# A change to a kernel

A Trainium2 kernel in raw Bass. Each change is traced through the code before it is run; then its result is given, and at the end why.

## The inputs

From the reference program:

~~~python
D_MODEL = 1024
BATCH = 1
SEQ = 512
DEPTH = 1
MLA_HEADS = 8
MLA_NOPE = 64
MLA_ROPE = 32
MLA_V = 64
MLA_Q_LORA = 512
MLA_KV_LORA = 256
DIL_HEADS = 8
DIL_HEAD_DIM = 64
DIL_PATTERNS = ((128, 1), (512, 4), (2048, 16))
DIL_WIDTH = DIL_HEADS * DIL_HEAD_DIM
MIX_WIDTH = MLA_HEADS * MLA_V + DIL_WIDTH
IN_COLS = MLA_Q_LORA + MLA_KV_LORA + MLA_ROPE + 3 * DIL_WIDTH
SPLITS = (MLA_Q_LORA,
          MLA_Q_LORA + MLA_KV_LORA,
          MLA_Q_LORA + MLA_KV_LORA + MLA_ROPE,
          MLA_Q_LORA + MLA_KV_LORA + MLA_ROPE + DIL_WIDTH,
          MLA_Q_LORA + MLA_KV_LORA + MLA_ROPE + 2 * DIL_WIDTH)
D_FF = 2816
CONV_WIDTH = 3
ROPE_THETA = 10000.0
EPS = 1e-6
Q_BLOCK = 128
NEG_INF = -1e30
DEPTH_2 = 2
MIX_WIDTH_2 = D_MODEL
DA_WIDTH = MIX_WIDTH_2 // 2
SC_WIDTH = MIX_WIDTH_2 // 4
LRU_WIDTH = MIX_WIDTH_2 - DA_WIDTH - SC_WIDTH
DA_HEAD_DIM = 64
DA_HEADS = DA_WIDTH // (2 * DA_HEAD_DIM)
NUM_BUCKETS = 32
MAX_DISTANCE = 128
SUBLN_EPS = 1e-5
SC_KERNEL = 3
def setup_inputs(seed=0):
    out = dict(first_inputs(seed))
    for name, value in second_inputs(seed + 1).items():
        if name != "x":
            out[name + "_2"] = value
    return out
def setup_inputs(seed=0):
    import zlib
    import numpy as np
    out = dict(_drawn_inputs(seed))
    spreads = {}
    factors = {'g_mix_norm': 5.883,
     'g_q_lat': 8.0,
     'g_kv_lat': 3.434,
     'g_mla_q_nope': 8.0,
     'g_mla_q_pe': 8.0,
     'g_mla_k_nope': 8.0,
     'g_mla_k_pe': 8.0,
     'g_dil_q': 8.0,
     'g_dil_k': 8.0,
     'b_conv': 4.054,
     'ffn1_norm_2': 4.244,
     'lam_k1_2': 5.199,
     'lam_k2_2': 8.0,
     'subln_gain_2': 20.081,
     'lru_conv_b_2': 113.392,
     'lru_ba_2': 200.0,
     'lru_bx_2': 200.0,
     'ffn2_norm_2': 6.284,
     'final_norm_2': 20.871,
     'lru_wa_2': 28.008,
     'lru_lambda_2': 25.312,
     'lru_conv_w_2': 8.0,
     'lru_wx_2': 8.0}
    for name, (base, spread) in spreads.items():
        noise = np.random.default_rng([zlib.crc32(name.encode()), seed]).standard_normal(out[name].shape)
        drawn = base * np.exp(spread * noise) if base else spread * noise
        out[name] = __import__('jax').numpy.asarray(drawn.astype(out[name].dtype))
    for name, factor in factors.items():
        out[name] = (out[name] * factor).astype(out[name].dtype)
    return out
~~~

## The kernel

This version passes the check below. Parts that the changes do not touch are left out, as marked.

~~~python
from contextlib import ExitStack
import math
import numpy as np
import concourse.bass as bass
from concourse import mybir
from concourse.alu_op_type import AluOpType as ALU
ACT = mybir.ActivationFunctionType
F32 = mybir.dt.float32
F32R = mybir.dt.float32r
I32 = mybir.dt.int32
P = 128
S = 512
D = 1024
DT = D // P
# ... lines 15 to 42 left out
UNIT = {name: n for n, name in enumerate(UNITS)}
# ... lines 44 to 56 left out
AT = {name: v for v, name in enumerate(STREAM)}
# ... lines 58 to 67 left out
STORED = {name: v for v, name in enumerate(stored_order())}
U_ALL = len(STORED)
def column_plan():
    at, n = {}, 0
    for name, w in (("c", 8), ("b_ada", 48), ("g_mix", 8), ("g_q_lat", 4), ("g_kv_lat", 2), ("g_q", 1),
                    ("g_k", 1), ("g_dq", 1), ("g_dk", 1), ("g_ffn", 8), ("w_conv0", 44), ("w_conv1", 44),
                    ("w_conv2", 44), ("b_conv", 44), ("final", 8), ("ffn1_0", 8), ("freq_dil", 1), ("freq_mla", 1)):
        at[name] = n
# ... lines 76 to 78 left out
    at, n = {}, 0
# ... lines 80 to 82 left out
        at[name] = n
        n += w
    return at, n
COL, NCOL = column_plan()
LCOL, NLCOL = layer_plan()
CONST = {name: n * P for n, name in enumerate(("ident", "ones", "perm64", "permq"))}
QAT = {3: (0, 0, 0), 2: (1, 0, 512), 0: (1, 384, 896), 1: (2, 0, 1024)}
KAT = {0: (0, 0, 0), 1: (1, 0, 512), 3: (1, 384, 896), 2: (2, 0, 1024)}
Q_ORDER = (3, 2, 0, 1)
MAP_AT = {(0, 3): (0, 0), (1, 3): (1, 0), (0, 1): (2, 0),
          (0, 2): (0, 0), (1, 1): (2, 0), (1, 2): (1, 0), (0, 0): (0, 384), (1, 0): (1, 384)}
MAP_STEP = (((0, 3), (1, 3), (0, 1)), ((0, 2), (1, 1), (1, 2), (0, 0), (1, 0)))
MAP_ROWS = {(0, 0): ((3, 1), slice(1, 4, 2)), (0, 1): ((3,), slice(3, 4)), (1, 0): ((2, 0), slice(0, 3, 2)), (1, 1): ((1, 2, 0), slice(0, 3))}
TWO_AT = {(0, 3): (0, 0), (1, 3): (1, 0), (0, 1): (2, 0), (1, 1): (5, 0),
          (0, 2): (0, 0), (1, 2): (1, 0), (0, 0): (0, 384), (1, 0): (1, 384)}
# ... lines 98 to 103 stand in the diff
C3 = TWO_PI - C1 - C2
MAGIC = 1.5 * 2 ** 23
LOG_EXP = "natural_log_exp_and_others"
SUB_EPS = 1e-5
class Signals:
    def __init__(self, nc, ctx):
        self.nc, self.ctx = nc, ctx
        self.sems, self.count, self.value, self.built = {}, {}, {}, False
    def inc(self, kind, *step, by=1):
        if kind not in self.sems:
            self.sems[kind] = self.ctx.enter_context(self.nc.semaphore("s_" + kind))
        self.count[kind] = self.count.get(kind, 0) + by
        if self.built:
            assert self.value[step] == (kind, self.count[kind]), (kind, step)
        else:
            assert step not in self.value, step
            self.value[step] = (kind, self.count[kind])
        return self.sems[kind], by
    def land(self, kind, *step):
        return self.inc(kind, *step, by=16)
    def at(self, *step):
        if not self.built:
            return None, 0
        kind, v = self.value[step]
        return self.sems[kind], v
# ... lines 129 to 133 left out
def build(nc, wstream, ada_in, x_in, pos_in, cols_in, layer_in, const_in, strip_in, bucket_in, rel_in, lru_in, y_out):
    scratch = nc.dram_tensor("bias_by_distance", (8, 640), F32, kind="Internal").ap()
    strips_dram = nc.dram_tensor("bias_strips", (8, P, S), F32, kind="Internal").ap()
    with ExitStack() as ctx:
        sig = Signals(nc, ctx)
        inc, land, at = sig.inc, sig.land, sig.at
# ... lines 140 to 172 left out
        sq = [place(f"sq{s}", [P, S]) for s in range(2)]
        sum_hi, sum_lo = (place(name, [P, S], F32R, at_sq + n * S * 4) for n, name in enumerate(("sum_hi", "sum_lo")))
# ... lines 175 to 177 left out
        rstd = place("rstd", [P, S])
        stat = [place(f"stat{s}", [P, 16]) for s in range(4)]
        ps = ctx.enter_context(nc.psum_tensor("ps", [P, 8, S], F32))
# ... lines 181 to 191 left out
        sin_dil, cos_dq, cos_dk = (region(name, 29 + n, [P, S]) for n, name in enumerate(("sin_dil", "cos_dq", "cos_dk")))
        strip_row = region("strip_row", 32, [P, S])
        kv_hi, kv_lo = region("kv_hi", 33, [P, 2, S], F32R), region("kv_lo", 35, [P, 2, S], F32R)
        angles = [region("angle_dil", 34, [P, S]), region("angle_mla", 35, [P, S])]
        pos_i, rel = region("pos_i", 36, [1, S], I32), region("rel", 33, [32, 8])
        sin_mla, cos_q, cos_k = (region(name, 37 + n, [P, S]) for n, name in enumerate(("sin_mla", "cos_q", "cos_k")))
        onehot, dist = region("onehot", 38, [32, 2 * 640]), region("dist", 25, [8, 640])
        E = [region(f"E{s}", 33 + 2.5 * s, [P, PACKED]) for s in range(2)]
        PT, vtok = region("PT", 38, [P, PACKED]), region("vtok", 40.5, [P, 4, P])
        E_pair = {p: E if p % 2 else [region(f"EX{p}{e}", 24 + 2.5 * e, [P, PACKED]) for e in range(2)] for p in range(4, 8)}
        PT_pair = (PT, region("PT_odd", 29, [P, PACKED]))
        seed_of = {"q": region("seed_q", 40, [P, S]), "kv": rstd, "z": region("seed_z", 21, [P, S])}
        r_of = {"q": region("r_q", 40, [P, S], F32R), "kv": place("r_kv", [P, S], F32R, at_rstd), "z": region("r_z", 21, [P, S], F32R)}
        rows, rows_4 = region("rows", 41.5, [P, 16 * 64], F32R), region("rows_4", 24, [P, 9 * 32], F32R)
        otok1, newton = region("otok1", 8, [P, S]), region("newton", 23, [P, S])
# ... lines 207 to 212 stand in the diff
            return up_hi if u == N_UP else whi[u % 2]
        def lo_of(u):
            return up_lo if u == N_UP else wlo[u % 2]
        def by_heads(w):
            return w[:].rearrange("p b n -> p (b n)").rearrange("p (k e n) -> p k e n", k=2, e=2)
        def of_heads(w):
            return w[:].rearrange("p b n -> p (b n)").rearrange("p (k h e d) -> p k h e d", k=2, h=8, e=2)
        SEL_Z, SEL_P, SEL_PE, SEL_LQ, SEL_LKV, ROW_R, ROW_ONE = 0, 34, 66, 98, 130, 162, 178
        QUARTER = {"pe": 2} | {("qp", j): j for j in range(2)} | {(kind, j): j for kind in ("qn", "kn") for j in range(4)} | {("z", j): j % 4 for j in range(8)}
        STATS_AFTER = {("qn", 0): ("pe", ("qn", 0)), ("qp", 0): (("qn", 1), ("qp", 0)), ("qn", 3): (("qn", 2), ("qn", 3)), ("qp", 1): (("qp", 1),),
                       ("kn", 1): (("kn", 0), ("kn", 1)), ("kn", 3): (("kn", 2), ("kn", 3))}
        TURN_GAIN = own[:, 4:6]
        TOKEN_RMS = own[:, 12:16]
        KV_EPS, Q_EPS, LOW_ROW = own[:, 1:2], own[:, 2:3], own[:, 6:7]
        def acc(a):
            return (sq if a >= 20 else tmp[2:4])[BY_DVE.index(a) % 2]
# ... lines 229 to 245 left out
        def C(name, w=P):
            return const[:, CONST[name]:CONST[name] + w]
        def col(name, j=0):
            return cols[:, COL[name] + j:COL[name] + j + 1]
        def lcol(l, name, j=0):
            return lc[l][:, LCOL[name] + j:LCOL[name] + j + 1]
        def bank(b, m=P, n=S, lo=0):
            return ps[lo:lo + m, b, 0:n]
# ... lines 254 to 258 left out
        SQUARES = (sq[0], sq[1], tmp[2], tmp[3])
        def ffn_scale(f, j):
            return mod[:, 40 + j:41 + j] if f == "c" else 0.5
        def ffn_gain(f, j):
            if f == "c":
                return col("ffn1_0", j)
# ... lines 265 to 298 left out
        def pe_program(pe):
# ... lines 300 to 310 left out
                        hi, lo = parts(kt)
                        ins = mm3(bank(banks[m]), u % 2, kt * 2 + m, P, hi, lo, kt == order[0], kt == order[-1], (hi_of(u), lo_of(u)))
                ins.then_inc(*inc("unit", "unit", u))
            def a_parts(kt):
                return ahi[:, kt, :], alo[:, kt, :]
            def total(b, key):
                pe.matmul(bank(b), C("ones"), rstd[:], start=True, stop=True).then_inc(*inc("total", "total", key))
            def total_halves(b, key):
                pe.wait_ge(*at("ones_r"))
                pe.wait_ge(*at("sum_lo", key))
                pe.matmul(bank(b), ones_r[:], sum_hi[:], start=True, stop=False)
                pe.matmul(bank(b), ones_r[:], sum_lo[:], start=False, stop=True).then_inc(*inc("total", "total", key))
# ... lines 323 to 328 stand in the diff
            def ada_rows(a):
                k = EARLY.index(a)
                pe.wait_ge(*at("early", a))
                if k >= 2:
                    pe.wait_ge(*at("ada_copy", EARLY[k - 2]))
                for kt in range(DT):
                    g = 32 * (kt % 4)
                    ins = pe.matmul(ps[g:g + 32, ROW_BANK[k % 2], 0:2 * P], c32[:, kt, :], early[:, a, 2 * kt:2 * kt + 2, :].rearrange("p b n -> p (b n)"),
                                    start=(kt < 4), stop=(kt >= 4))
                ins.then_inc(*inc("ada_rows", "ada_rows", a))
            def ada_columns(a):
                k = EARLY.index(a)
                pe.wait_ge(*at("ada_copy", a))
# ... lines 342 to 346 left out
            def warm(n):
                for _ in range(n):
                    pe.matmul(bank(7), C("ones"), x[:, 0, :], start=True, stop=True)
# ... lines 350 to 357 left out
            def ada_sums(a, b):
                pe.wait_ge(*at("ada_sum", a))
                for m in range(2):
                    ins = pe.transpose(ps[:, b, P * m:P * (m + 1)], acc(a)[:, P * m:P * (m + 1)], C("ident"))
# ... lines 362 to 365 left out
            pe.matmul(bank(1), C("ones")[0:1, :], tmp[1][0:1, :], start=True, stop=True).then_inc(*inc("pos", "pos"))
            ada_rows(4)
            pe.wait_ge(*at("x_added", DT - 1))
            total(3, "x")
# ... lines 370 to 394 left out
            for l in range(LAYERS):
                pe.wait_ge(*at("lam_products", l))
                ins = pe.matmul(ps[:, 1, 2 * l:2 * l + 2], C("ones")[0:64, :], lsmall[l][0:64, 0:2], start=True, stop=True)
# ... lines 398 to 404 left out
            def lat_sum(kind, j):
                pe.wait_ge(*at("lat_sq", kind, j))
                b, w = (3, SEL_LQ) if kind == "q" else (2, SEL_LKV)
                for g in range(4):
                    ins = pe.matmul(ps[32 * g:32 * g + 32, b, :], sel[:, w:w + 32], sq[j % 2][:], start=(j == 0), stop=False)
# ... lines 410 to 412 left out
            pe.wait_ge(*at("rstd", "x"))
# ... lines 414 to 421 left out
            def product(t):
# ... lines 423 to 446 left out
                for n, (wh, wl, hi, lo) in enumerate(blocks):
# ... lines 448 to 451 left out
            def statistics(*tiles):
# ... lines 453 to 456 left out
                for t in tiles:
# ... lines 458 to 460 left out
                    pe.matmul(ps[g:g + 32, b, :], sel[0:k, w:w + 32], sq[NORMED.index(t) % 2][0:k, :], start=first, stop=last).then_inc(*inc("stat", "stat", t))
# ... lines 462 to 472 left out
            def scale(t, b, *free):
                for step in free:
                    pe.wait_ge(*at(*step))
                if t == "rms":
                    pe.wait_ge(*at("r", "kv"))
                    for j in range(4):
                        ins = pe.matmul(ps[:, b, j:j + 1], r_of["kv"][:, P * j:P * (j + 1)].bitcast(F32), rows[:, 512:513].bitcast(F32), start=True, stop=True)
                elif t == "pe":
                    pe.wait_ge(*at("r", "q"))
                    ins = pe.matmul(bank(b, 96), rows_4[:, 192:288], r_of["q"][:], start=True, stop=True)
                elif t[0] == "qn":
                    ins = pe.matmul(bank(b), rows[:, P * t[1]:P * t[1] + P], r_of["q"][:], start=True, stop=True)
                elif t[0] == "qp":
                    ins = pe.matmul(bank(b), rows_4[:, P * t[1]:P * t[1] + P], r_of["q"][:], start=True, stop=True)
                elif t[0] == "kn":
                    pe.wait_ge(*at("r", "kv"))
                    ins = pe.matmul(bank(b), rows[:, P * t[1]:P * t[1] + P], r_of["kv"][:], start=True, stop=True)
                else:
                    pe.wait_ge(*at("r", "z"))
                    ins = pe.matmul(bank(b), rows[:, P * t[1]:P * t[1] + P], r_of["z"][:], start=True, stop=True)
                ins.then_inc(*inc("scale", "scale", t))
# ... lines 494 to 518 left out
            def head_values(h, *free):
# ... lines 520 to 525 left out
                for j in range(4):
                    ins = pe.transpose(ps[:, 4, P * j:P * (j + 1)], src[:, P * j:P * (j + 1)], C("ident"))
                ins.then_inc(*inc("values", "values", h))
            def head_turn(h, banks):
                maps = E[h % 2] if h < 8 else E_pair[h // 2][h % 2]
                pe.wait_ge(*(at("exp", h) if h < 8 else at("norm", h)))
                for b in banks:
# ... lines 533 to 538 left out
                    for j in range(4):
                        if KAT[j][0] == b:
                            for i in range(j, 4):
                                src, to = QAT[i][2] + P * j, KAT[j][1] + P * (i - j)
                                ins = pe.transpose(ps[:, (3, 4, 3)[b], to:to + P], maps[:, src:src + P], C("ident"))
# ... lines 544 to 568 left out
            def pair_features(p):
                pe.wait_ge(*at("otok", p))
                for i in range(4):
                    ins = pe.transpose(ps[:, 5, P * i:P * (i + 1)], otok1[:, P * i:P * (i + 1)], C("ident"))
# ... lines 573 to 587 left out
            for n, t in enumerate(PROJECTED):
# ... lines 589 to 740 left out
            def feed_forward(f, a_key, before, root):
                for i in range(HALF):
# ... lines 743 to 751 left out
                    if i == 0 and root:
# ... lines 753 to 784 left out
            def layer(l):
# ... lines 786 to 794 left out
                def quarter(n):
# ... lines 796 to 799 left out
                    if n == 0:
                        pe.wait_ge(*at("rstd", f"in2{l}"))
# ... lines 802 to 825 left out
                def values(h, *free):
# ... lines 827 to 829 left out
                    for j in range(4):
                        ins = pe.transpose(ps[:, 4, P * j:P * (j + 1)], z2[:, 8 + h, P * j:P * (j + 1)], C("ident"))
                    ins.then_inc(*inc("values", "values2", l, h))
                def turn(h, banks, *free):
                    for step in free:
                        pe.wait_ge(*at(*step))
                    for b in banks:
                        pe.wait_ge(*(at("turned2", l, h, 0) if b == 2 else at("prob2", l, h)))
                        for j in range(4):
                            if KAT[j][0] == b:
                                for i in range(j, 4):
                                    src, to = QAT[i][2] + P * j, KAT[j][1] + P * (i - j)
                                    ins = pe.transpose(ps[:, (3, 4, 3)[b], to:to + P], EE[h % 2][0][:, src:src + P], C("ident"))
# ... lines 843 to 856 left out
                def features(h):
                    pe.wait_ge(*at("otok", l, h))
                    for i in range(4):
                        ins = pe.transpose(ps[:, 5, P * i:P * (i + 1)], otok[:, P * i:P * (i + 1)], C("ident"))
# ... lines 861 to 968 left out
            total_last("end", "x_21")
        def act_program(act):
# ... lines 971 to 977 left out
            def root(b, key):
                if key != "x":
                    act.preload_act_table_set(LOG_EXP)
                act.wait_ge(*at("total", key))
                act.activation(rstd[:], bank(b), ACT.Ln, bias=EPS if key == "x" else 0.0, scale=1.0 / D).then_inc(*inc("total_read", "mean_log", key))
                act.wait_ge(*at("mean_log", key))
                act.activation(rstd[:], rstd[:], ACT.Exp, scale=-0.5).then_inc(*inc("total_read", "total_read", key))
            def halves(key):
                if key == "10":
                    act.activation(ones_r[:], C("ones"), ACT.Copy).then_inc(*inc("ones_r", "ones_r"))
                act.wait_ge(*at("added", key, DT - 1))
                act.activation(sum_hi[:], rstd[:], ACT.Copy).then_inc(*inc("sum_hi", "sum_hi", key))
            def residual(name, gain, sum_key, banks_done, j0=0):
                for m in range(2 if gain else 0):
                    j = j0 + m
                    act.wait_ge(*at(name, j))
                    if gain:
                        if j == 0 and banks_done:
                            act.wait_ge(*at(*banks_done))
# ... lines 997 to 1002 stand in the diff
            def unscaled(j):
                act.wait_ge(*at("x_wo", j))
                act.wait_ge(*at("gain", 1))
                if j == 4:
                    act.wait_ge(*at("unit", N_WO + 3))
                act.activation(ahi[:, j, :], x[:, j, :], ACT.Copy, scale=gcol[:, 8 + j:9 + j]).then_inc(*inc("a_hi", "a_hi", "conv0", j))
            def modulated(key, g, sh):
                for j in range(DT):
                    if j == 6:
                        act.wait_ge(*at("sh_mm"))
                        act.activation(FIRST_SHIFT, ps[:, 4, 0:2], ACT.Copy).then_inc(*inc("first_shift", "first_shift"))
# ... lines 1014 to 1018 left out
            act.dma_start(cols[:], cols_in).then_inc(*land("d_cols", "cols"))
            act.dma_start(pos_i[:], pos_in).then_inc(*land("d_pos", "pos_i"))
            act.dma_start(const[:, 0:2 * P], const_in[:, 0:2 * P]).then_inc(*land("d_const", "const"))
            act.dma_start(const[:, 2 * P:4 * P], const_in[:, 4 * P:6 * P]).then_inc(*land("d_perm", "perm"))
            for l in range(LAYERS):
                act.dma_start(lc[l][:], layer_in[l]).then_inc(*land("d_lc", "lc", l))
            act.dma_start(rel[:], rel_in).then_inc(*land("d_hot", "rel"))
            act.dma_start(onehot[:], bucket_in[0:32, 0:1280]).then_inc(*land("d_hot", "onehot"))
# ... lines 1027 to 1031 left out
            act.preload_act_table_set(LOG_EXP)
            def own_gain(n, i):
                name, lo, w = (("g_q", 0, 64), ("g_q", 64, 32), ("g_k", 0, 64), ("freq_mla", 64, 32))[n]
                return act.activation(gains[w * i:w * i + w, n:n + 1], col(name)[lo:lo + w], ACT.Copy)
            OWN_GAIN = ((3, 0), (3, 2), (1, 0), (1, 2), (0, 0), (2, 0))
            for j in range(2, DT):
# ... lines 1038 to 1041 left out
                act.activation(SQUARES[j % 4][:], x[:, j, :], ACT.Square).then_inc(*inc("x_sq", "x_sq", "x", j))
# ... lines 1043 to 1051 left out
            def split_half(u, e):
                act.wait_ge(*at("raw", AT[UNITS[u]]))
                w = slice(8 * e, 8 * e + 8)
# ... lines 1055 to 1060 left out
            root(3, "x")
# ... lines 1062 to 1084 left out
            act.dma_start(strip_row[:], strip_in[0]).then_inc(*land("d_strip", "strip", 0))
            for l in range(LAYERS):
                act.dma_start(bd[l][:], lru_in[l]).then_inc(*land("d_bd", "bd", l))
            for l in range(LAYERS):
# ... lines 1089 to 1092 left out
                act.activation(a[:, 8:10], a[:, 8:10], ACT.Exp, scale=-1.0).then_inc(*inc("decay_act", "decay_e", l))
            act.wait_ge(*at("lam_sum"))
            for l in range(LAYERS):
                ins = act.activation(lsmall[l][:, 2:4], ps[:, 1, 2 * l:2 * l + 2], ACT.Exp)
            ins.then_inc(*inc("decay_act", "lam_exp"))
            for l in range(LAYERS):
                a = lsmall[l]
                act.wait_ge(*at("decay_1", l))
                act.activation(a[:, 12:14], a[:, 10:12], ACT.Ln).then_inc(*inc("decay_act", "decay_ln", l))
            act.wait_ge(*at("perm"))
            for name, by, gain in (("k", "permq", "g_k"),):
                act.activation(turn_by[name][:], C(by), ACT.Copy, scale=col(gain))
            act.wait_ge(*at("own_clear"))
            act.activation(tmp[3][:, 0:64].rearrange("p (g n) -> p g n", g=4), C("ident").rearrange("p (g n) -> p g n", g=4)[:, :, 16:32], ACT.Copy, scale=-1.0,
                           accum_out=LOW_ROW).then_inc(*inc("low_row", "low_row"))
            act.wait_ge(*at("turn_clear"))
            for i in range(4):
                ins = act.activation(turn_by["q"][32 * i:32 * i + 32, 32 * i:32 * i + 32], C("permq")[64:96, 64:96], ACT.Copy, scale=col("g_q")[64:96])
            ins.then_inc(*inc("turn_by", "turn_by"))
            def latent(kind, j, b, hi, gain, u=None):
                if u is not None:
                    act.wait_ge(*at("unit", u))
                act.activation(hi[:, j, :], bank(b), ACT.Copy, scale=col(gain, j)).then_inc(*inc("lat_hi", "lat_hi", kind, j))
                if j >= 2 or kind == "kv":
                    act.wait_ge(*at("lat_sum", "q", j - 2 if kind == "q" else j + 2))
                act.activation(sq[j % 2][:], bank(b), ACT.Square).then_inc(*inc("lat_sq", "lat_sq", kind, j))
# ... lines 1119 to 1121 left out
            for n, (cos, sin) in enumerate(((cos_dq, sin_dil), (cos_q, sin_mla))):
# ... lines 1123 to 1130 left out
            def split_queries(g):
# ... lines 1132 to 1134 left out
                for n, (a, b, lo, w) in enumerate(QUERY_PARTS):
# ... lines 1136 to 1140 left out
            act.preload_act_table_set(LOG_EXP)
            def squares(t, rows, b):
# ... lines 1143 to 1147 left out
                act.activation(sq[n % 2][0:rows, :], bank(b, rows), ACT.Square).then_inc(*inc("tile", "tile", t))
# ... lines 1149 to 1165 left out
            def z_move(j, b, quarters=range(4)):
# ... lines 1167 to 1171 left out
                for r in quarters:
                    w, to = slice(32 * r, 32 * r + 32), 32 * (r ^ 1)
# ... lines 1174 to 1180 left out
            def head_seed(kind, b, bias):
# ... lines 1182 to 1184 left out
                act.activation(out[:], bank(b), ACT.Ln, bias=bias).then_inc(*inc("head_seed", "head_log", kind))
                act.wait_ge(*at("head_log", kind))
                act.activation(out[:], out[:], ACT.Exp, scale=-0.5).then_inc(*inc("head_seed", "head_seed", kind))
# ... lines 1188 to 1209 left out
            def head_exp(h):
                act.wait_ge(*at("top", h))
                st, e = stat[h % 2], E[h % 2]
                for i in Q_ORDER:
                    w = slice(QAT[i][2], QAT[i][2] + P * (i + 1))
                    ins = act.activation(e[:, w], e[:, w], ACT.Exp, bias=st[:, 4 + i:5 + i], accum_out=st[:, 8 + i:9 + i])
# ... lines 1216 to 1242 left out
            def pair_exp(p, step):
                act.wait_ge(*at("pair_top", p, step))
                for e in range(2):
                    st, maps = stat_pair(p, e), E_pair[p][e]
                    for i in MAP_ROWS[step, e][0]:
                        w = slice(QAT[i][2], QAT[i][2] + P * (i + 1))
                        ins = act.activation(maps[:, w], maps[:, w], ACT.Exp, bias=st[:, 4 + i:5 + i], accum_out=st[:, 8 + i:9 + i])
# ... lines 1250 to 1312 left out
            root(6, "wo")
# ... lines 1314 to 1316 left out
            def convolved(f, i, m, off):
# ... lines 1318 to 1330 left out
                act.activation(tmp[b][:], first_gate[m][:] if i == 0 and off == 0 else bank(b), ACT.Identity, bias=col("b_conv", j), scale=col("w_conv2", j))\
                    .then_inc(*inc("conv_1", "conv_1", f, i, off, m))
            def feed_forward(f, sum_key, gain, root_key=None):
                for i in range(HALF):
# ... lines 1335 to 1339 left out
                    if i == 0 and root_key:
                        root(6, root_key)
# ... lines 1342 to 1356 left out
                for c in range(4):
# ... lines 1358 to 1361 left out
                    residual("x_" + f, gain, sum_key, None, 2 * c)
            feed_forward("c", "10", lambda j: ffn_gain("c", j))
            def layer(l):
# ... lines 1365 to 1368 left out
                root(6, f"in2{l}")
                act.preload_act_table_set(LOG_EXP)
# ... lines 1371 to 1377 left out
                def exp(h, step):
                    act.wait_ge(*at("top2", l, h, step))
                    for m in range(2):
                        st, e = stat[2 * (h % 2) + m], EE[h % 2][m]
                        for i in TWO_ROWS[step][0]:
                            w = slice(QAT[i][2], QAT[i][2] + P * (i + 1))
                            ins = act.activation(e[:, w], e[:, w], ACT.Exp, bias=st[:, 4 + i:5 + i], accum_out=st[:, 8 + i:9 + i])
# ... lines 1385 to 1397 left out
                def sub_square(h):
# ... lines 1399 to 1401 left out
                    for i in range(4):
                        ins = act.activation(sq[0][:, P * i:P * (i + 1)], ps[:, 5, P * i:P * (i + 1)], ACT.Square, accum_out=tiny(h, SUM)[:, i:i + 1])
                    ins.then_inc(*inc("sub_sq", "sub_sq", l, h))
                def sub_seed(h):
                    act.wait_ge(*at("sub_mean", l, h))
                    act.activation(tiny(h, LOG), tiny(h, MEAN), ACT.Ln, scale=1.0 / P).then_inc(*inc("sub_seed", "sub_log", l, h))
                    act.wait_ge(*at("sub_log", l, h))
                    act.activation(tiny(h, SEED), tiny(h, LOG), ACT.Exp, scale=-0.5).then_inc(*inc("sub_seed", "sub_seed", l, h))
# ... lines 1410 to 1421 left out
                def lru_gates(f):
# ... lines 1423 to 1430 left out
                    act.preload_act_table_set(LOG_EXP)
                    act.activation(W[3][:], W[1][:], ACT.Exp, scale=nsp).then_inc(*inc("tanh", "tanh", l, f))
                def lru_sqrt(f):
# ... lines 1434 to 1436 left out
                    act.preload_act_table_set(LOG_EXP)
# ... lines 1438 to 1499 left out
                act.preload_act_table_set(LOG_EXP)
                sub_square(3)
                sub_seed(3)
                split(k + 12)
                head_out(3)
                split(k + 13)
                split(k + 14)
                for c in range(4):
                    residual(f"x_wout{l}", lambda j: lcol(l, "ffn2", j), f"2{l}", None, 2 * c)
                    if c in (1, 3):
                        split(k + 15 + c // 2)
                if l + 1 < LAYERS:
                    feed_forward(f"2{l}", f"1{l + 1}", lambda j: ffn_gain(f"2{l}", j), f"2{l}")
                else:
# ... lines 1514 to 1520 stand in the diff
                r = AT[UNITS[u]] % 2
                dve.tensor_tensor(lo_of(u)[:], raw[r][:], hi_of(u)[:].bitcast(F32), ALU.subtract).then_inc(*inc("lo_dve", "lo", u))
            def root(key):
                dve.wait_ge(*at("total_read", key))
                if key == "x":
                    dve.tensor_scalar(sq[0][:], bank(3), -0.5 / D, -0.5e-6, ALU.mult, ALU.add).then_inc(*inc("rstd", "mean", key))
                    dve.tensor_tensor(sq[1][:], rstd[:], rstd[:], ALU.mult).then_inc(*inc("rstd", "seed_2", key))
                    dve.wait_ge(*at("seed_2", key))
                    dve.tensor_tensor(sq[1][:], sq[1][:], sq[0][:], ALU.mult).then_inc(*inc("rstd", "seed_m", key))
                    dve.wait_ge(*at("seed_m", key))
                    dve.scalar_tensor_tensor(rstd[:], sq[1][:], 1.5, rstd[:], ALU.add, ALU.mult).then_inc(*inc("rstd", "rstd", key))
                    return
                if key not in ("wo", "end"):
                    dve.wait_ge(*at("added", key, DT - 1))
                dve.tensor_tensor(sq[1][:], rstd[:], rstd[:], ALU.mult).then_inc(*inc("rstd", "seed_2", key))
                dve.wait_ge(*at("seed_2", key))
                dve.scalar_tensor_tensor(sq[1][:], bank(6), -0.5 / D, sq[1][:], ALU.mult, ALU.mult).then_inc(*inc("rstd", "seed_m", key))
                dve.wait_ge(*at("seed_m", key))
                dve.scalar_tensor_tensor(rstd[:], sq[1][:], 1.5, rstd[:], ALU.add, ALU.mult).then_inc(*inc("rstd", "rstd", key))
            def halves(key):
                dve.wait_ge(*at("sum_hi", key))
                dve.tensor_tensor(sum_lo[:], rstd[:], sum_hi[:].bitcast(F32), ALU.subtract).then_inc(*inc("sum_lo", "sum_lo", key))
            def clear(key):
                dve.memset(rstd[:], D * 1e-6 / P).then_inc(*inc("clear", "clear", key))
            def add_square(key, j):
                dve.wait_ge(*at("x_sq", key, j))
                dve.wait_ge(*(at("added", key, j - 1) if j else at("clear", key)))
                dve.tensor_tensor(rstd[:], rstd[:], sq[j % 2][:], ALU.add).then_inc(*inc("added", "added", key, j))
            def residual(step, name, scale, gain, sum_key, j0):
                dve.wait_ge(*at(*step))
                if sum_key == "end" and j0 == DT - 2:
                    j = DT - 2
# ... lines 1553 to 1560 stand in the diff
                        .then_inc(*inc("x", name, j0 + m))
                if gain:
                    for m in range(2):
                        j = j0 + m
                        dve.wait_ge(*at("a_hi", sum_key, j))
                        dve.scalar_tensor_tensor(alo[:, j, :], x[:, j, :], gain(j), ahi[:, j, :].bitcast(F32), ALU.mult, ALU.subtract)\
                            .then_inc(*inc("a", "a", sum_key, j))
                for m in range(2):
                    add_square(sum_key, j0 + m)
            def modulated(key, root_key, n_gain, g, sh):
                dve.wait_ge(*at("rstd", root_key))
                dve.wait_ge(*at("gain", n_gain))
                for j in range(DT + 1):
                    if j < DT:
                        if j >= 4:
                            dve.wait_ge(*at("a", key, j - 4))
                        dve.scalar_tensor_tensor(tmp[j % 4][:], x[:, j, :], gcol[:, g + j:g + j + 1], rstd[:], ALU.mult, ALU.mult)\
# ... lines 1578 to 1622 left out
            def first_scaled(j):
                dve.wait_ge(*at("gain0", j // 2))
                dve.wait_ge(*(at("a", "first", j - 4) if j >= 4 else at("rstd", "x")))
                dve.scalar_tensor_tensor(tmp[j % 4][:], x[:, j, :], gcol[:, j:j + 1], rstd[:], ALU.mult, ALU.mult)\
# ... lines 1627 to 1631 left out
            def x_added(j):
                dve.wait_ge(*at("x_sq", "x", j))
                if j == 1:
                    dve.tensor_tensor(rstd[:], SQUARES[0][:], SQUARES[1][:], ALU.add).then_inc(*inc("x_added", "x_added", j))
                else:
                    dve.wait_ge(*at("x_added", j - 1))
                    dve.tensor_tensor(rstd[:], rstd[:], SQUARES[j % 4][:], ALU.add).then_inc(*inc("x_added", "x_added", j))
            def split_half(u, e):
                dve.wait_ge(*at(*(("hi", u) if e else ("hi_half", u))))
                w = slice(8 * e, 8 * e + 8)
# ... lines 1642 to 1644 left out
            for j in range(2):
                dve.tensor_tensor(SQUARES[j][:], x[:, j, :], x[:, j, :], ALU.mult).then_inc(*inc("x_sq_dve", "x_sq", "x", j))
            dve.wait_ge(*at("x_sq", "x", 0))
# ... lines 1648 to 1651 left out
            for n, f in enumerate((col("freq_dil"), gains[:, 3:4])):
# ... lines 1653 to 1655 left out
            root("x")
# ... lines 1657 to 1702 left out
            def latent(kind, j, b, hi, lo, gain):
                dve.wait_ge(*at("lat_sq", kind, j))
                dve.scalar_tensor_tensor(lo[:, j, :], bank(b), col(gain, j), hi[:, j, :].bitcast(F32), ALU.mult, ALU.subtract)\
                    .then_inc(*inc("lat_lo", "lat_lo", kind, j))
            def angle(n):
# ... lines 1708 to 1714 left out
                for i, c in enumerate((C1, C2, C3)):
# ... lines 1716 to 1726 left out
            for n, (cos, other, g, g_other) in enumerate(((cos_dq, cos_dk, col("g_dq"), col("g_dk")), (cos_q, cos_k, gains[:, 1:2], col("g_k")))):
# ... lines 1728 to 1731 left out
            def split_queries(g):
                u = N_QB + g
                for n, (a, b, lo, w) in enumerate(QUERY_PARTS):
# ... lines 1735 to 1792 left out
            def head(t, b):
                dve.wait_ge(*at("scale", t))
                tile, rows, _, _, _ = source(t)
                if t[0] in ("qn", "kn"):
# ... lines 1797 to 1799 left out
                    for e in range(2):
                        w = slice(64 * e, 64 * e + 64)
# ... lines 1802 to 1875 left out
            def pair_norm(p):
                for e in range(2):
# ... lines 1878 to 1881 left out
                    for i in Q_ORDER:
                        w = slice(QAT[i][2], QAT[i][2] + P * (i + 1))
# ... lines 1884 to 1997 left out
            root("wo")
            modulated("conv", "wo", 1, 8, 24)
            def convolve(f, i, off):
                for d, w in ((1, "w_conv1"), (2, "w_conv0")):
                    for m in range(2):
                        j, b = 2 * i + m + off * FT, 2 * off + m
                        dve.wait_ge(*(at("conv_1", f, i, off, m) if d == 1 else at("conv_2", f, i, off, m)))
                        dve.scalar_tensor_tensor(tmp[b][:, d:], first_gate[m][:, 0:S - d] if i == 0 and off == 0 else bank(b, n=S - d), col(w, j), tmp[b][:, d:], ALU.mult, ALU.add)\
                            .then_inc(*(inc("conv", "conv_2", f, i, off, m) if d == 1 else
                                        inc("conv", "up_out" if off else "gate_out", f, i, m)))
            def feed_forward(f, sum_key, root_key=None):
                for i in range(HALF):
# ... lines 2010 to 2012 left out
                    if f == "c":
                        if i in (2, 4, 6, 8):
                            ada_acc(19 + i // 2)
                        if i == 0:
                            dve.wait_ge(*at("unit", g))
                            for m in range(2):
                                dve.tensor_tensor(first_gate[m][:], bank(m), rstd[:], ALU.mult).then_inc(*inc("first_gate", "first_gate", m))
# ... lines 2020 to 2029 left out
                    else:
                        if i == 0:
                            if root_key:
                                root(root_key)
                        split(g + 2)
                        dve.wait_ge(*at("unit", g))
                        if i == 0:
                            dve.wait_ge(*at("rstd", root_key))
                        for m in range(2):
                            if i > 0:
                                dve.wait_ge(*at("hidden", f, 2 * i - 2 + m))
                            dve.tensor_tensor(tmp[m][:], bank(m), rstd[:], ALU.mult).then_inc(*inc("gate_out", "gate_out", f, i, m))
# ... lines 2042 to 2054 left out
                clear(sum_key)
                if f == "c":
                    dve.wait_ge(*at("mod", U_ADA - 1))
                for c in range(4):
# ... lines 2059 to 2062 left out
                    residual(("unit", u) if u < len(UNITS) - 1 else ("end_mm",), "x_" + f, lambda j: ffn_scale(f, j), None if sum_key == "end" else (lambda j: ffn_gain(f, j)), sum_key, 2 * c)
            feed_forward("c", "10")
            def layer(l):
                feed_forward(f"1{l}", f"in2{l}", f"1{l}")
                k = UNIT[f"in2{l}", IN2_ORDER[0]]
                def z_out(t):
# ... lines 2069 to 2073 left out
                    dve.tensor_tensor(z2[:, t, :], bank(2 * n + m if n < 2 else 6 + m), rstd[:], ALU.mult).then_inc(*inc("z2", "z2", l, t))
# ... lines 2075 to 2094 left out
                def prob(h):
# ... lines 2096 to 2106 left out
                    for i in Q_ORDER:
                        w = slice(QAT[i][2], QAT[i][2] + P * (i + 1))
# ... lines 2109 to 2183 left out
                root(f"in2{l}")
                dve.wait_ge(*at("rstd", f"in2{l}"))
# ... lines 2186 to 2260 left out
                x_part(1)
                head_out(3)
                for c in range(2, DT):
                    x_part(c)
                    if c == 3:
                        split(k + 13)
                split(k + 14)
                for c in range(4):
                    residual(("unit", k + 13 + c // 2) if c % 2 else ("out_rest", l, 2 * c + 1), f"x_wout{l}", lambda j: 1.0,
                             lambda j: lcol(l, "ffn2", j), f"2{l}", 2 * c)
                    if c in (1, 3):
                        split(k + 15 + c // 2)
# ... lines 2273 to 2283 stand in the diff
            pool.memset(small[:, 4:5], 1.0 / 32)
            pool.memset(small[:, 3:4], 1.0).then_inc(*inc("constants", "smalls"))
            pool.memset(turn_by["q"][:], 0.0).then_inc(*inc("constants", "turn_clear"))
            pool.memset(sel[:], 0.0).then_inc(*inc("constants", "sel_clear"))
            pool.memset(own[:], 1.0).then_inc(*inc("constants", "own_clear"))
            pool.wait_ge(*at("own_clear"))
            for low in (0, 16):
                pool.memset(sel[:, SEL_LQ + low:SEL_LQ + low + 6], 1e-6 / 512)
                pool.memset(sel[:, SEL_LKV + low:SEL_LKV + low + 2], 1e-6 / 256)
                ins = pool.memset(sel[:, SEL_LKV + low + 2:SEL_LKV + low + 4], 1.0 / 256)
            ins.then_inc(*inc("constants", "sel_lat"))
            pool.wait_ge(*at("sel_lat"))
# ... lines 2296 to 2310 left out
            by_quarter = C("ident").rearrange("p (g n) -> p g n", g=4)
            pool.tensor_tensor(own[:, 3:4], C("ident")[:, 2:3], C("ident")[:, 3:4], ALU.add).then_inc(*inc("constants", "own_a"))
            pool.tensor_tensor(own[:, 7:8], C("ident")[:, 18:19], C("ident")[:, 19:20], ALU.add).then_inc(*inc("constants", "own_b"))
# ... lines 2314 to 2317 left out
            pool.tensor_tensor(sel[:, ROW_ONE + 24:ROW_ONE + 25], C("ident")[:, 70:71], C("ident")[:, 86:87], ALU.add).then_inc(*inc("constants", "row_one"))
# ... lines 2319 to 2325 left out
            pool.dma_start(scratch, dist[:]).then_inc(*land("d_scratch", "scratch"))
            pool.wait_ge(*at("scratch"))
            pool.dma_start(strips_dram, bass.AP(tensor=scratch.tensor, offset=P - 1, ap=[[640, 8], [-1, P], [1, S]]))\
                .then_inc(*land("d_strips", "strips"))
# ... lines 2330 to 2339 left out
            for r in range(4):
                w, at_ = slice(32 * r, 32 * r + 32), COL["g_dq"]
# ... lines 2342 to 2352 left out
            for n, w in enumerate((slice(0, 2), slice(2, 8))):
                pool.dma_start(kt_[64:96, w, :], kpe[64:96, :].unsqueeze(1).broadcast_to([32, w.stop - w.start, S])).then_inc(*land(f"d_kpe{n}", "k_pe", n))
# ... lines 2355 to 2359 left out
            pool.dma_start(strip_row[:], strip_in[1]).then_inc(*land("d_dil", "strip", 1))
            def strip(l, h, m):
                pool.wait_ge(*at("strips"))
                pool.dma_start(strip2[h % 2][m][:], strips_dram[2 * h + m]).then_inc(*land(f"d_strip{h % 2}{m}", "strip2", l, h, m))
            def feed_forward(f):
                if f == "c":
                    return
                for i in range(HALF):
                    for m in range(2):
                        pool.wait_ge(*at("silu", f, i, m))
                        pool.tensor_tensor(tmp[m][:], tmp[m][:], rstd[:], ALU.mult).then_inc(*inc("silu_r", "silu_r", f, i, m))
# ... lines 2371 to 2396 left out
        def sp_program(sp):
            def load(v):
                name, slot, sem = STREAM[v], raw[v % 2], f"ld{v % 2}"
                if v >= 2:
                    gone = STREAM[v - 2]
                    sp.wait_ge(*(at("ada_part", gone[1], DT - 1) if gone[0] == "ada" else at("lo", UNIT[gone])))
                if name[0] == "wo" or name[0][:4] == "wout":
                    pair, half = name[1] % 2, name[1] // 2 if name[0] == "wo" else 1 - name[1] // 2
                    for n in range(2):
                        sp.dma_start(slot[:, 8 * n:8 * n + 8, :], wstream[STORED["w_o" + name[0][2:], 2 * pair + n]][:, 8 * half:8 * half + 8, :])\
                            .then_inc(*(land(sem, "raw", v) if n else land(sem, "raw_half", v)))
                else:
                    sp.dma_start(slot[:], wstream[STORED[name]]).then_inc(*land(sem, "raw", v))
            for n in range(2):
                sp.dma_start(x[:, 4 * n:4 * n + 4, :], x_in[:, 4 * n:4 * n + 4, :]).then_inc(*land(f"d_x{n}", "x", n))
            for a in EARLY:
                if a == 5:
                    load(0)
                sp.dma_start(early[:, a], ada_in[a]).then_inc(*land(f"d_side{a}", "early", a))
            for v in range(1, len(STREAM)):
                load(v)
                if STREAM[v] == ("ada", 11):
                    for n in range(2):
# ... lines 2420 to 2430 stand in the diff
            program(Mute())
        sig.built = True
        sig.count = {}
        for program, engine in programs:
            program(engine)
    return list(range(U_ADA - ADA_EARLY))
def blocks_of(w, order):
    out = np.zeros((len(order), P, P), w.dtype)
    for n, b in enumerate(order):
        if b is not None:
            kt, c, width = b
# ... lines 2442 to 2452 left out
def ada_units(v, first, end):
    order = wide_order(end - first, 256 * first)
# ... lines 2455 to 2498 left out
def constants():
    ident = np.eye(P)
    ones = np.ones((P, P))
    blk64 = np.kron(np.eye(2), np.ones((64, 64)) / 64)
# ... lines 2503 to 2513 left out
    const = np.concatenate([ident, ones, blk64, blkq, perm64, permq], 1).astype(np.float32)
# ... lines 2515 to 2529 left out
def kernel(**inputs):
# ... lines 2531 to 2537 left out
    cols = columns_of(COL, NCOL, {
# ... lines 2539 to 2543 left out
        "final": v["final_norm_2"], "ffn1_0": v["ffn1_norm_2"][0], "freq_dil": np.tile(freq[64], 4), "freq_mla": freq_mla})
    layers = []
    lru = np.zeros((LAYERS, P, 4, P), np.float32)
    for l in range(LAYERS):
        lam = np.zeros((4, P), np.float32)
        for n, name in enumerate(("lam_q1_2", "lam_k1_2", "lam_q2_2", "lam_k2_2")):
# ... lines 2550 to 2557 left out
        for n, name in enumerate(("lru_wa_2", "lru_wx_2")):
# ... lines 2559 to 2578 left out
    args.append(nc.dram_tensor("y_out", (P, DT, S), F32, kind="ExternalOutput").ap())
    arrays["wstream"] = stream_of(v, build(nc, *args))
    r = _run(nc, [arrays], core_ids=[0])
    y = r.results[0]["y_out"]
    return np.ascontiguousarray(y.transpose(1, 0, 2).reshape(D, S).T)[None]
~~~

## The check

Each version is built for the chip and then run in the instruction-level simulator with its race detector on. The run must end, and the outputs must be finite and agree with the reference within bounds. A version can fail by a data race, a semaphore race, a deadlock, NaN or inf, wrong values, a read of memory that it has not written, or a refusal by the build. The simulator fills memory that was never written with NaN and refuses most reads of bytes that still belong to an earlier tile.

## Change 1, to the kernel above

~~~diff
--- before.py
+++ after.py
@@ -98,6 +98,7 @@
 TWO_STEP = (((0, 3), (1, 3), (0, 1), (1, 1)), ((0, 2), (1, 2), (0, 0), (1, 0)))
 TWO_ROWS = (((3, 1), slice(1, 4, 2)), ((2, 0), slice(0, 3, 2)))
 PACKED = 1280
+OUT_PIECES = ((0, 0, 4), (0, 4, 4), (1, 0, 4), (1, 4, 2), (1, 6, 1), (1, 7, 1))
 TWO_PI = 2 * math.pi
 C1 = 6.28125
 C2 = float(np.round((TWO_PI - C1) * 2 ** 22) / 2 ** 22)
@@ -207,6 +208,7 @@
         turn_by = {"q": region("turn_q", 41, [P, P]), "k": region("turn_k", 41.25, [P, P])}
         sh32, sh_part = region("sh32", 43.5, [P, DT, 32]), region("sh_part", 42, [P, 2 * P])
         first_gate = [region(f"first_gate{m}", 42 + m, [P, S]) for m in range(2)]
+        END = (slice(0, 256), slice(256, S))
         FIRST_SHIFT = own[:, 8:10]
         up_hi, up_lo = region("up_hi", 33, [P, UB, P], F32R), region("up_lo", 37, [P, UB, P], F32R)
         def hi_of(u):
@@ -323,6 +325,13 @@
             def total_last(key, last):
                 pe.wait_ge(*at("added", key, DT - 2))
                 pe.wait_ge(*at(last, 3))
+                if key == "end":
+                    for n, w in enumerate(END):
+                        pe.matmul(ps[:, 6 + n, w], C("ones"), rstd[:, w], start=True, stop=False)
+                    for n, w in enumerate(END):
+                        pe.wait_ge(*at("end_sq", n))
+                        pe.matmul(ps[:, 6 + n, w], C("ones"), sq[1][:, w], start=False, stop=True).then_inc(*inc("total", "end_total", n))
+                    return
                 pe.matmul(bank(6), C("ones"), rstd[:], start=True, stop=False)
                 pe.wait_ge(*at("x_sq", key, DT - 1))
                 pe.matmul(bank(6), C("ones"), sq[1][:], start=False, stop=True).then_inc(*inc("total", "total", key))
@@ -997,6 +1006,13 @@
                         act.activation(ahi[:, j, :], x[:, j, :], ACT.Copy, scale=gain(j)).then_inc(*inc("a_hi", "a_hi", sum_key, j))
                 for m in range(2):
                     j = j0 + m
+                    if sum_key == "end" and j == DT - 1:
+                        act.preload_act_table_set(LOG_EXP)
+                        act.wait_ge(*at("added", sum_key, j - 2))
+                        for n, w in enumerate(END):
+                            act.wait_ge(*at("end_x", n))
+                            act.activation(sq[1][:, w], x[:, j, w], ACT.Square).then_inc(*inc("x_sq", "end_sq", n))
+                        return
                     act.wait_ge(*at(name, j))
                     act.wait_ge(*(at("added", sum_key, j - 2) if j >= 2 else at("clear", sum_key)))
                     act.activation(sq[m][:], x[:, j, :], ACT.Square).then_inc(*inc("x_sq", "x_sq", sum_key, j))
@@ -1514,7 +1530,11 @@
                     feed_forward(f"2{l}", "end", None, f"2{l}")
             for l in range(LAYERS):
                 layer(l)
-            root(6, "end")
+            for n, w in enumerate(END):
+                act.wait_ge(*at("end_total", n))
+                act.activation(rstd[:, w], ps[:, 6 + n, w], ACT.Ln, scale=1.0 / D).then_inc(*inc("total_read", "end_log", n))
+                act.wait_ge(*at("end_log", n))
+                act.activation(rstd[:, w], rstd[:, w], ACT.Exp, scale=-0.5).then_inc(*inc("total_read", "end_seed", n))
         def dve_program(dve):
             def split(u):
                 dve.wait_ge(*at("hi", u))
@@ -1553,8 +1573,9 @@
                     dve.scalar_tensor_tensor(x[:, j, :], bank(2), scale(j), x[:, j, :], ALU.mult, ALU.add).then_inc(*inc("x", name, j))
                     add_square("end", j)
                     dve.wait_ge(*at("unit", len(UNITS) - 1))
-                    dve.scalar_tensor_tensor(x[:, j + 1, :], bank(3), scale(j + 1), x[:, j + 1, :], ALU.mult, ALU.add)\
-                        .then_inc(*inc("x", name, j + 1))
+                    for n, w in enumerate(END):
+                        dve.scalar_tensor_tensor(x[:, j + 1, w], ps[:, 3, w], scale(j + 1), x[:, j + 1, w], ALU.mult, ALU.add)\
+                            .then_inc(*inc("x", "end_x", n))
                     return
                 for m in range(2):
                     dve.scalar_tensor_tensor(x[:, j0 + m, :], bank(2 * (j0 // 2 % 2) + m), scale(j0 + m), x[:, j0 + m, :], ALU.mult, ALU.add)\
@@ -2273,11 +2294,17 @@
                 feed_forward(f"2{l}", f"1{l + 1}" if l + 1 < LAYERS else "end", f"2{l}")
             for l in range(LAYERS):
                 layer(l)
-            root("end")
-            dve.wait_ge(*at("rstd", "end"))
-            for j in range(DT):
-                dve.wait_ge(*at("x_sq", "end", j))
-                dve.scalar_tensor_tensor(x[:, j, :], x[:, j, :], col("final", j), rstd[:], ALU.mult, ALU.mult).then_inc(*inc("y", "y", j))
+            for n, w in enumerate(END):
+                r, t = rstd[:, w], sq[1][:, w]
+                dve.wait_ge(*at("end_seed", n))
+                dve.tensor_tensor(t, r, r, ALU.mult).then_inc(*inc("rstd", "end_seed_2", n))
+                dve.wait_ge(*at("end_seed_2", n))
+                dve.scalar_tensor_tensor(t, ps[:, 6 + n, w], -0.5 / D, t, ALU.mult, ALU.mult).then_inc(*inc("rstd", "end_seed_m", n))
+                dve.wait_ge(*at("end_seed_m", n))
+                dve.scalar_tensor_tensor(r, t, 1.5, r, ALU.add, ALU.mult).then_inc(*inc("rstd", "end_rstd", n))
+                dve.wait_ge(*at("end_rstd", n))
+                for j in range(DT):
+                    dve.scalar_tensor_tensor(x[:, j, w], x[:, j, w], col("final", j), r, ALU.mult, ALU.mult).then_inc(*inc("y", "y", n, j))
         def pool_program(pool):
             pool.memset(small[:, 0:1], 1e-6)
             pool.memset(small[:, 2:3], math.pi / 2)
@@ -2420,11 +2447,11 @@
                         sp.wait_ge(*at("head", ("qp", n)))
                         for i in range(4):
                             sp.dma_start(qt[64:96, 4 * n + i, :], q_turned[32 * i:32 * i + 32, n, :]).then_inc(*land(f"d_qpe{4 * n + i}", "q_pe", 4 * n + i))
-            for j, n in ((0, 2), (2, 2), (4, 2), (6, 1), (7, 1)):
-                sp.wait_ge(*at("y", j + n - 1))
-                sp.dma_start(y_out[:, j:j + n, :], x[:, j:j + n, :]).then_inc(*land(f"d_side{j}", "out", j))
-            for j in (0, 2, 4, 6, 7):
-                sp.wait_ge(*at("out", j))
+            for n_out, (w, j, n) in enumerate(OUT_PIECES):
+                sp.wait_ge(*at("y", w, j + n - 1))
+                sp.dma_start(y_out[:, j:j + n, END[w]], x[:, j:j + n, END[w]]).then_inc(*land(f"d_side{n_out}", "out", w, j))
+            for w, j, n in OUT_PIECES:
+                sp.wait_ge(*at("out", w, j))
         programs = ((sp_program, nc.sync), (act_program, nc.scalar), (pe_program, nc.tensor), (dve_program, nc.vector),
                     (pool_program, nc.gpsimd))
         for program, _ in programs:
~~~

### Trace

1. Hunks in order.
- `OUT_PIECES`: six output pieces (half, first j, count).
- `END`: token halves 0:256 and 256:512.
- PE `total_last("end")`: four matmuls into `ps[:, 6, 0:256]` and `ps[:, 7, 256:512]`, reading `rstd` and `sq[1]` halves; waits `end_sq`; increments `total` as `end_total`.
- ACT `residual`, j = 7 of "end": preload, wait `added`(end, 5), two Squares into `sq[1]` halves after `end_x`; increments `x_sq` as `end_sq`.
- ACT tail: `root(6, "end")` replaced by Ln and Exp per half, bank 6+n into `rstd[:, w]`; `total_read`.
- DVE `residual`: the update of `x[:, 7]` from bank 3 in two halves; `x` as `end_x`.
- DVE tail: Newton step and eight scalings per half; banks 6, 7, `rstd`, `sq[1]`, `x`; `rstd`, `y`. The waits on `x_sq`(end, j) are gone.
- SP: six stores on `d_side0`..`d_side5`, formerly `d_side0, 2, 4, 6, 7`.

2. Step names. Removed steps: (`x_21`, 7), `x_sq`(end, 7), `total`(end), `mean_log`(end), `total_read`(end), `seed_2`(end), `seed_m`(end), `rstd`(end), `y`(j), `out`(j). ACT returns before `at(name, j)` for j = 7; PE returns before `at("x_sq", key, DT - 1)`; both `root("end")` calls are gone. PE's `at(last, 3)` is ("x_21", 3), still produced. Every new key is unique: ("y", n, j), ("out", w, j) with w, j in (0,0), (0,4), (1,0), (1,4), (1,6), (1,7). No printed line looks up a removed key. Each semaphore kind keeps one incrementing engine: `total` PE, `x_sq` ACT in this phase, `x`, `rstd`, `y` DVE.

3. DVE `end_x`. After `wait unit last`, two ops read `ps[:, 3, w]` and write `x[:, 7, w]`. One PSUM input, an immediate scale 0.5 (`ffn_scale`), legal. No other engine touches bank 3 at this time: ACT reads `x` only, PE writes 6 and 7.

4. ACT Squares. Half n waits `end_x` n, so the read of `x[:, 7, w]` follows its write. The write to `sq[1]` overwrites the square of j = 5, read by `add_square("end", 5)`; `act.wait_ge(*at("added", sum_key, j - 2))` with j - 2 = 5 closes that. Square of half 0 overlaps DVE's half 1 update on disjoint columns of `x`.

5. PE matmuls. `added`(end, 6) is awaited first, so `rstd` holds eps plus squares 0..6. Group 0 opens in bank 6, group 1 in bank 7. The Trainium skill, "PSUM — Partial Sum Buffer", states that a first matmul clears the written-bits of its whole bank only; the two groups sit in different banks, so neither clears the other. Second matmuls accumulate on the same columns after `end_sq` n. Outputs are 256 fp32 columns, within one bank.

6. Bank 7 is a new writer here. Is an earlier reader of bank 7 still in flight? Printed readers: `z_out` reads `6 + m` on DVE, well before the last feed-forward; DVE increments `added`(end, 6) later through chains of its own waits (`added` j-1, `x_sq`), and PE waits on it. The down matmuls of the last feed-forward land in banks `2 * (j0 // 2 % 2) + m`, 0..3. Any ACT use of bank 7 in the layer would be in left-out lines; ACT's later `x_sq`(end, 6) is awaited by `add_square("end", 6)`, which PE awaits, so anything ACT signalled earlier lies behind that chain.

7. ACT Ln of half 0 writes `rstd[:, 0:256]` after `end_total` 0. PE readers of `rstd`: matmul 1 (half 0) and matmul 2 (half 1), both issued before matmul 3, which increments. The Trainium skill, "TensorE: Matmul & The Clock Gate", states that matmuls start and end in program order, so both reads are done. ACT reads bank 6 while matmul 4 writes bank 7: different banks. Ln of half 1 waits `end_total` 1. Exp waits `end_log` n on the same engine.

8. DVE tail, half 0. `end_seed` 0 orders the read of `rstd[:, 0:256]`. Writing `t = sq[1][:, 0:256]`: its PE reader, matmul 3, is complete (`end_total` 0 → ACT → `end_seed` 0). Matmul 4 reads `sq[1][:, 256:512]`, disjoint. DVE reads bank 6 after ACT's Ln of it completed (`end_log` 0 precedes `end_seed` 0); ACT meanwhile reads bank 7. No bank is shared by two engines. Half 1: DVE reads bank 7 after `end_seed` 1, same chain. Each Newton op waits on the previous one, and the scalings wait `end_rstd` n.

9. Removed waits on `x_sq`(end, j): the scaling overwrites `x[:, j, w]`, which ACT's Squares read. For j ≤ 6, DVE's `add_square` already waited on `x_sq`(end, j). For j = 7, `end_sq` n → PE matmul → `end_total` n → ACT → `end_seed` n → DVE. The read-after-write of `x` on DVE itself: j ≤ 6 through `x` → ACT → `x_sq` → DVE; j = 7 through `end_x` n and the same chain. Half 0's scaling of `x[:, 7, 0:256]` does not touch what Square 1 reads.

10. Deadlock. DVE: `end_x` 0, 1, then waits `end_seed` 0. ACT: `end_sq` 0, 1, then waits `end_total` 0. PE: waits `end_sq` 0, 1. Every wait is fed by an op that precedes any wait on it; no cycle. Lines between ACT's residual and the tail are left out.

11. Values. Sum = 128 partitions × D·1e-6/128 plus squares, scale 1/D, no bias; the old `root` used bias 0.0 for this key, and the Newton formulas match per half. Omitting `bias` is the form `sub_seed` uses.

12. Stores. `y` counts run (0,0)..(0,7), (1,0)..(1,7). Piece (0,0,4) waits (0,3); (0,4,4) waits (0,7); (1,0,4) waits (1,3); (1,4,2) waits (1,5); then (1,6), (1,7). All 8 × 512 columns are covered once. Runs are 1 KiB, at most 512 of them on each side of a DMA.

13. Semaphores `d_side0`..`5`. Each carries at most one earlier DMA, the `early` load with `d_side{a}`; one store each now, so no two stores share one. Can the wait for 32 be met wrongly, or a store's increments mix with an unfinished load? PE's `ada_rows` waits `at("early", a)` long before the `y` chain that gates each store. `EARLY` is left out; a = 4 and 5 appear in printed lines, `ada_rows(4)` is printed, and the call for 5 is left out. A name absent from `EARLY` is simply a new semaphore with target 16.

14. Weighing. No fault follows from printed lines. The riskiest new access is the write into bank 7 and ACT's Ln overwriting `rstd[:, 0:256]` beside PE and DVE work; `pe.wait_ge(*at("added", key, DT - 2))` and `act.wait_ge(*at("end_total", n))` close them. A lookup of a removed step in unprinted lines remains the residual risk. The forecast is a pass.

Verdict before the run: it passes the check (chance of passing: 85 in 100).

### Result

The version passed the check. It also gave the right result on a Trainium2 chip.

## Why change 1 passed

A near version failed with a data race:

~~~text
PsumBankConflict: PSUM bank conflict (core 0): Activation READ(ps) and the earlier PE WRITE(ps) both use PSUM bank 6, partitions 0-31, and nothing orders them: the earlier instruction is PE instruction #11161 and engine Activation is only synchronized with PE instructions through #11160.
Prior Instruction I-15756 :  PE Matmult wait:S[s_x_sq]>=71 out=[dt.float32@ps_set+3328:[[4096, 128], [1, 256]]] in=[dt.float32@sq1_76_set+256:[[512, 128], [1, 256]], dt.float32@const_60_set+128:[[512, 128], [1, 128]]] start_tensor_calc=False stop_tensor_calc=True tile_size=(128, 128) tile_position=(0, 0)  update:S[s_total]++1
[cut]
~~~

From that version to this one:

~~~diff
--- before.py
+++ after.py
@@ -326,10 +326,12 @@
                 pe.wait_ge(*at("added", key, DT - 2))
                 pe.wait_ge(*at(last, 3))
-                pe.matmul(bank(6), C("ones"), rstd[:], start=True, stop=False)
                 if key == "end":
                     for n, w in enumerate(END):
+                        pe.matmul(ps[:, 6 + n, w], C("ones"), rstd[:, w], start=True, stop=False)
+                    for n, w in enumerate(END):
                         pe.wait_ge(*at("end_sq", n))
-                        pe.matmul(ps[:, 6, w], C("ones"), sq[1][:, w], start=False, stop=True).then_inc(*inc("total", "end_total", n))
+                        pe.matmul(ps[:, 6 + n, w], C("ones"), sq[1][:, w], start=False, stop=True).then_inc(*inc("total", "end_total", n))
                     return
+                pe.matmul(bank(6), C("ones"), rstd[:], start=True, stop=False)
                 pe.wait_ge(*at("x_sq", key, DT - 1))
                 pe.matmul(bank(6), C("ones"), sq[1][:], start=False, stop=True).then_inc(*inc("total", "total", key))
@@ -1531,5 +1533,5 @@
             for n, w in enumerate(END):
                 act.wait_ge(*at("end_total", n))
-                act.activation(rstd[:, w], ps[:, 6, w], ACT.Ln, scale=1.0 / D).then_inc(*inc("total_read", "end_log", n))
+                act.activation(rstd[:, w], ps[:, 6 + n, w], ACT.Ln, scale=1.0 / D).then_inc(*inc("total_read", "end_log", n))
                 act.wait_ge(*at("end_log", n))
                 act.activation(rstd[:, w], rstd[:, w], ACT.Exp, scale=-0.5).then_inc(*inc("total_read", "end_seed", n))
@@ -2298,5 +2300,5 @@
                 dve.tensor_tensor(t, r, r, ALU.mult).then_inc(*inc("rstd", "end_seed_2", n))
                 dve.wait_ge(*at("end_seed_2", n))
-                dve.scalar_tensor_tensor(t, ps[:, 6, w], -0.5 / D, t, ALU.mult, ALU.mult).then_inc(*inc("rstd", "end_seed_m", n))
+                dve.scalar_tensor_tensor(t, ps[:, 6 + n, w], -0.5 / D, t, ALU.mult, ALU.mult).then_inc(*inc("rstd", "end_seed_m", n))
                 dve.wait_ge(*at("end_seed_m", n))
                 dve.scalar_tensor_tensor(r, t, 1.5, r, ALU.add, ALU.mult).then_inc(*inc("rstd", "end_rstd", n))
~~~

The two token halves of the final norm run as a pipeline: ScalarE starts the Ln of half 0 after `end_total` 0, while TensorE may still be writing the sum of half 1. The index `ps[:, 6 + n, w]` keeps this safe, because half 0 lives in bank 6 and half 1 in bank 7.

The near version kept both halves in `ps[:, 6, w]`. Its message names a matmul with output offset 3328 = 6 × 512 + 256 and input `sq1_76_set+256`: the half 1 matmul, in bank 6, columns 256:512. That is PE instruction #11161, and ScalarE was ordered only through #11160, the matmul behind `end_total` 0. The reader's instruction line is cut from the message. The printed code has one ScalarE read of bank 6 that waits on `end_total` 0 and not on `end_total` 1: the Ln of half 0, on columns 0:256.

The rule comes from the message and from the Trainium skill, "PSUM — Partial Sum Buffer": two engines in one bank × quadrant collide even on disjoint columns. No chip run of the near version is shown. Its VectorE read of `ps[:, 6, w]` for half 0 could also overlap ScalarE's Ln of half 1 (the message shown does not report this pair); `6 + n` removes that too.

Within each bank the order is a chain of waits: `end_total` n, `end_log` n, `end_seed` n.

The trace in hindsight. Step 7 decided it: "ACT reads bank 6 while matmul 4 writes bank 7: different banks", the pair that the near version broke. Step 8 closed the VectorE and ScalarE overlap the same way. Step 14 ranked earlier users of bank 7 and the `rstd` overwrite as riskiest, and credited two waits instead of the `6 + n` index. Steps 2, 6, 10 and 13 rested on left-out lines: lookups of removed steps, any ScalarE use of bank 7, its code before the tail, and `EARLY`. The pass settles these for the checker: no stale lookup, no race on bank 7, no deadlock, no semaphore race on `d_side0` to `d_side5`.

To carry over. When one PSUM result is split into column pieces with a semaphore each, check that a reader released by the first piece does not share a bank × quadrant with the matmul still writing the next piece, or with another engine reading it. Disjoint columns do not separate them.
